# A change to a kernel

A Trainium2 kernel in Tile. Each change is traced through the code before it is run; then its result is given, and at the end why.

## The inputs

From the reference program:

~~~python
D_MODEL = 1024
BATCH = 1
SEQ = 512
DEPTH = 1
HEAD_DIM = 64
NSA_HEADS = D_MODEL // (2 * HEAD_DIM)
NSA_KV_GROUPS = max(1, NSA_HEADS // 4)
NSA_HPG = NSA_HEADS // NSA_KV_GROUPS
NSA_CMP_LEN = 32
NSA_CMP_STRIDE = 16
NSA_CMP_HID = 128
NSA_SEL_BLOCK = 64
NSA_SEL_TOP = 16
NSA_WINDOW = 512
NSA_Q_CHUNK = 64
MOBA_HEADS = D_MODEL // (2 * HEAD_DIM)
MOBA_BLOCK = 256
MOBA_TOP = 3
MOBA_Q_CHUNK = 32
N_EXPERTS = 32
TOP_K = 4
D_FF = 1024
SWIGLU_LIMIT = 7.0
SWIGLU_ALPHA = 1.702
MOE_BLOCK = 128
EPS = 1e-6
NEG = -1e30
FORCE_SCORE = 1e4
NSA_W = NSA_HEADS * HEAD_DIM
NSA_KV_W = NSA_KV_GROUPS * HEAD_DIM
MOBA_W = MOBA_HEADS * HEAD_DIM
MIX_W = NSA_W + MOBA_W
IN_WIDTHS = (NSA_W, NSA_KV_W, NSA_KV_W, NSA_KV_W, NSA_KV_W, NSA_KV_W, NSA_KV_W,
             3 * NSA_HEADS, MOBA_W, MOBA_W, MOBA_W)
IN_W = sum(IN_WIDTHS)
kernel_name = 'hybrid_nsa_moba_moe_block'
_gather_blocks = jax.vmap(jax.vmap(lambda blocks, idx: blocks[idx]))
_drawn_inputs = setup_inputs
def setup_inputs(seed: int = 0) -> dict:
    key = jax.random.key(seed)
    ks = jax.random.split(key, 21)
    n = jax.random.normal
    f32 = jnp.float32
    D = D_MODEL
    return {
        'x': n(ks[0], (BATCH, SEQ, D), f32),
        'c': n(ks[1], (BATCH, D), f32),
        'ada_w': n(ks[2], (DEPTH, D, 6 * D), f32) * (0.5 * D ** -0.5),
        'ada_b': n(ks[3], (DEPTH, 6 * D), f32) * 0.01,
        'ln1_g': 1.0 + 0.01 * n(ks[4], (DEPTH, D), f32),
        'ln2_g': 1.0 + 0.01 * n(ks[5], (DEPTH, D), f32),
        'w_in': n(ks[6], (DEPTH, D, IN_W), f32) * D ** -0.5,
        'nsa_q_gain': 1.0 + 0.01 * n(ks[7], (DEPTH, HEAD_DIM), f32),
        'nsa_k_gain': 1.0 + 0.01 * n(ks[8], (DEPTH, HEAD_DIM), f32),
        'nsa_cmp_pos': 0.1 * n(ks[9], (DEPTH, 2, NSA_CMP_LEN, HEAD_DIM), f32),
        'nsa_cmp_w1': n(ks[10], (DEPTH, 2, NSA_CMP_LEN * HEAD_DIM, NSA_CMP_HID), f32) * (NSA_CMP_LEN * HEAD_DIM) ** -0.5,
        'nsa_cmp_w2': n(ks[11], (DEPTH, 2, NSA_CMP_HID, HEAD_DIM), f32) * NSA_CMP_HID ** -0.5,
        'moba_q_gain': 1.0 + 0.01 * n(ks[12], (DEPTH, HEAD_DIM), f32),
        'moba_k_gain': 1.0 + 0.01 * n(ks[13], (DEPTH, HEAD_DIM), f32),
        'w_out': n(ks[14], (DEPTH, MIX_W, D), f32) * MIX_W ** -0.5,
        'router_w': n(ks[15], (DEPTH, D, N_EXPERTS), f32) * D ** -0.5,
        'router_b': 0.01 * n(ks[16], (DEPTH, N_EXPERTS), f32),
        'exp_w1': n(ks[17], (DEPTH, N_EXPERTS, D, 2 * D_FF), f32) * D ** -0.5,
        'exp_b1': 0.01 * n(ks[18], (DEPTH, N_EXPERTS, 2 * D_FF), f32),
        'exp_w2': n(ks[19], (DEPTH, N_EXPERTS, D_FF, D), f32) * D_FF ** -0.5,
        'exp_b2': 0.01 * n(ks[20], (DEPTH, N_EXPERTS, D), f32),
    }
def setup_inputs(seed=0):
    import zlib
    import numpy as np
    out = dict(_drawn_inputs(seed))
    spreads = {}
    factors = {'ada_b': 3.58,
     'ln1_g': 8.0,
     'ln2_g': 4.694,
     'nsa_q_gain': 8.0,
     'nsa_k_gain': 8.0,
     'nsa_cmp_pos': 4.675,
     'moba_q_gain': 8.0,
     'moba_k_gain': 8.0,
     'router_b': 4.72,
     'exp_b1': 24.57,
     'exp_b2': 64.0}
    for name, (base, spread) in spreads.items():
        noise = np.random.default_rng([zlib.crc32(name.encode()), seed]).standard_normal(out[name].shape)
        drawn = base * np.exp(spread * noise) if base else spread * noise
        out[name] = jnp.asarray(drawn.astype(out[name].dtype))
    for name, factor in factors.items():
        out[name] = (out[name] * factor).astype(out[name].dtype)
    return out
~~~

## The kernel

This version passes the check below. Parts that the changes do not touch are left out, as marked.

~~~python
import itertools
from contextlib import ExitStack
import concourse.bass as bass
import concourse.tile as tile
from concourse import mybir
from concourse.masks import make_identity
from concourse._compat import with_exitstack
F32 = mybir.dt.float32
F32R = mybir.dt.float32r
BF = mybir.dt.bfloat16
I32 = mybir.dt.int32
AF = mybir.ActivationFunctionType
ALU = mybir.AluOpType
AX = mybir.AxisListType
PSUM = bass.MemoryType.PSUM
P = 128
S = 512
NT = S // P
D = 1024
KD = D // P
DH = 64
NE = 32
EPS = 1e-6
NEG = -1e30
NONE = -3e38
ALPHA = 1.702
RAW_BUFS = 6
POOL_LO = (2, 14, 22)
LOAD_AHEAD = 3
MOD_W = 256
WY_BUFS = 2
W_BUFS = 5
B2_AT = 2
EARLY = 1
ZCP = 4
PTB = 4
UNITS = ((0, 1), (1, 1), (2, 2), (4, 2), (6, 2))
@with_exitstack
def block_kernel(ctx, tc, x, c, ada_w, ada_b, ln1_g, ln2_g, w_in, nsa_q_gain, nsa_k_gain, nsa_cmp_pos,
# ... lines 40 to 42 left out
    V, A, G, T = nc.vector, nc.scalar, nc.gpsimd, nc.tensor
    psz = ctx.enter_context(tc.tile_pool(name="psz", bufs=3, space=PSUM))
    psd = ctx.enter_context(tc.tile_pool(name="psd", bufs=1, space=PSUM))
    big = itertools.cycle([psz, psz, psz, psd])
    psm = ctx.enter_context(tc.tile_pool(name="psm", bufs=2, space=PSUM))
    psc = ctx.enter_context(tc.tile_pool(name="psc", bufs=2, space=PSUM))
    cst = ctx.enter_context(tc.tile_pool(name="cst", bufs=1))
    rawp = ctx.enter_context(tc.tile_pool(name="rawp", bufs=RAW_BUFS))
    raw_pools = itertools.repeat(rawp)
    def load_raw(src_aps, name, pool=None):
        r = (pool or next(raw_pools)).tile([P, 2048], F32, tag="raw", name=name)
        for dst, src in src_aps(r):
            nc.sync.dma_start(dst, src)
        return r
    wp = ctx.enter_context(tc.tile_pool(name="wp", bufs=W_BUFS))
    def split(r, n=2048, h=1024, eng=itertools.repeat(nc.vector), lows=None, piece=1024):
        parts = []
        for o in range(0, n, h):
            w = min(h, n - o)
            hi = next(w_pools).tile([P, 1024], F32R, tag="w", name="whi")
            lo = next(w_pools).tile([P, 1024], F32R, tag="w", name="wlo") if lows is None else lows[:, o:o + w]
            e = next(eng)
            for p in range(0, w, piece):
                q = min(p + piece, w)
                A.copy(hi[:, p:q], r[:, o + p:o + q])
                e.tensor_sub(lo[:, p:q], r[:, o + p:o + q], hi[:, p:q].bitcast(F32))
            parts.append((hi, lo))
        return parts
    def mm3(o, lhi, llo, rhi, rlo, start, stop, **kw):
        T.matmul(o, lhi, rhi, start=start, stop=False, **kw)
        T.matmul(o, lhi, rlo, start=False, stop=False, **kw)
        T.matmul(o, llo, rhi, start=False, stop=stop, **kw)
    ident = cst.tile([P, P], F32, name="ident")
    make_identity(nc, ident)
    mhalf = cst.tile([P, 32], F32, name="mhalf")
    G.memset(mhalf, -0.5)
    piota = cst.tile([P, 1], F32, name="piota")
    G.iota(piota, pattern=[[0, 1]], base=0, channel_multiplier=1, allow_small_or_imprecise_dtypes=True)
    siota = cst.tile([P, P], F32, name="siota")
    G.iota(siota, pattern=[[1, P]], base=0, channel_multiplier=0, allow_small_or_imprecise_dtypes=True)
    g2row = cst.tile([P, D], F32, name="g2row")
    def rsqrt(o, ssum, inv_n, tmp):
        p, n = ssum.shape
        V.tensor_scalar(tmp, ssum, inv_n, EPS, op0=ALU.mult, op1=ALU.add)
        G.tensor_tensor(o, tmp, mhalf[:p, :n], op=ALU.pow)
    rowp = ctx.enter_context(tc.tile_pool(name="rowp", bufs=1))
    g1row = rowp.tile([P, D], F32, tag="row", name="g1row")
    right = ctx.enter_context(ExitStack())
    left = ctx.enter_context(ExitStack())
    attc = left.enter_context(tc.tile_pool(name="attc", bufs=1))
    vrow = attc.tile([32, P], F32, name="vrow")
# ... lines 94 to 98 left out
    vcol = attc.tile([P, 32], F32, name="vcol")
    ccol, ln1c, abc = vcol[:, 0:8], vcol[:, 8:16], vcol[:, 16:32]
    zpool = left.enter_context(tc.tile_pool(name="zpool", bufs=1))
    qnT = zpool.tile([P, 4, S], F32, name="qnT")
    qmT = zpool.tile([P, 4, S], F32, name="qmT")
    kmT = zpool.tile([P, 4, S], F32, name="kmT")
    knT = zpool.tile([P, 2, S], F32, name="knT")
    vsel = zpool.tile([P, NT, 128], F32, name="vsel")
    vwin = zpool.tile([P, NT, 128], F32, name="vwin")
    vmob = zpool.tile([P, NT, 512], F32, name="vmob")
    gate3 = zpool.tile([P, NT, 24], F32, name="gate3")
    kcT = zpool.tile([P, 64], F32, name="kcT")
    kvT = zpool.tile([P, 2, 2, 264], F32, name="kvT")
    pcT = zpool.tile([P, 2, S], F32, name="pcT")
    vcpad = zpool.tile([P, 2, 4, 64], F32, name="vcpad")
    cond = attc.tile([P, KD], F32, name="cond")
    ones = attc.tile([P, P], F32, name="ones")
    V.memset(ones, 1.0)
    def mod_row(n, dst, pool, psum):
# ... lines 118 to 120 left out
        am = pool.tile([P, 512], F32, tag="am", name="am")
        G.memset(am, 0.0)
        nc.sync.dma_start(am[0:1, :], ada_b[0:1, 512 * n:512 * n + 512])
        for p in range(0, 512, MOD_W):
            for k in range(KD):
                c0 = 512 * (k % 4) + p
                V.scalar_tensor_tensor(am[:, p:p + MOD_W], rr[k // 4][:, c0:c0 + MOD_W], cond[:, k:k + 1],
                                       am[:, p:p + MOD_W], op0=ALU.mult, op1=ALU.add)
        pr = psum.tile([P, 512], F32, tag="ps", name="prow")
        T.matmul(pr, ones, am, start=True, stop=True)
        A.copy(dst[:, 512 * (n % 2):512 * (n % 2) + 512], pr)
    early = left.enter_context(tc.tile_pool(name="early", bufs=2))
    heads = [(qnT[:, j, :], knT[:, b, :], s, j + 4 * s, 3 * (j + 4 * s) + 1 + b)
             for j in range(4) for b in range(2) for s in range(2)]
    heads += [(qmT[:, m, :], kmT[:, m, :], s, 2 * m + s, None) for m in range(4) for s in range(2)]
    states = []
    def scores(ap=None):
        if len(states) == len(heads):
            return
        qT, kT, s, h, gsrc = heads[len(states)]
        sm = early.tile([P, 4, 4], F32, tag="sm", name="sm", bufs=4)
        if ap is None:
            pr = kvT.rearrange("p a b c -> p (a b c)")[:, :1024]
        else:
            pr = wp.tile([P, 1024], F32, tag="w", name="pr")
        pr1 = (next(pr1_pools) or ap).tile([P, 256], F32, tag="pr1", name="pr1")
        tiles = [pr[:, 0:128], pr1, pr[:, 128:512], pr[:, 512:1024]]
        for i in range(NT):
            n = P * (i + 1)
            ps = (psc if ap is None else next(score_pools)).tile([P, 512], F32, tag="ps", name="ps")
            T.matmul(ps[:, :n], qT[64 * s:64 * s + 64, P * i:P * i + P], kT[64 * s:64 * s + 64, :n],
                     start=True, stop=True)
            sb = (early if ap is None else next(sb_pools) or ap).tile([P, 512], F32, tag="sb", name="sb")
            V.tensor_tensor_reduce(sb[:, :n], ps[:, :n], dtile[:, 384 - P * i:512],
                                   scale=-0.125 * 2.0 ** -(h + 1), scalar=-NEG,
                                   op0=ALU.add, op1=ALU.min, accum_out=sm[:, 0, i:i + 1])
            A.activation(tiles[i], sb[:, :n], AF.Exp, scale=-1.0, bias=sm[:, 0, i:i + 1],
                         accum_out=sm[:, 1, i:i + 1])
        V.reciprocal(sm[:, 2, :], sm[:, 1, :])
        for i in range(NT):
            G.tensor_scalar(tiles[i], tiles[i], sm[:, 2, i:i + 1],
                            1.0 if gsrc is None else gate3[:, i, gsrc:gsrc + 1], op0=ALU.mult, op1=ALU.mult)
        states.append(tiles)
    score_pools = itertools.cycle([psc, psc, psd])
    sb_pools = itertools.cycle([early, early, None, None])
    pr1_pools = itertools.cycle([early, early, None, None])
    with ExitStack() as zc:
        hp = zc.enter_context(tc.tile_pool(name="hp", bufs=1))
        wz = zc.enter_context(tc.tile_pool(name="wz", bufs=1))
        w_pools = itertools.cycle([wp] * W_BUFS + [wz])
        rawz = zc.enter_context(tc.tile_pool(name="rawz", bufs=1))
        raw_pools = itertools.cycle([rawz] + [rawp] * RAW_BUFS)
        hw = zc.enter_context(tc.tile_pool(name="hw", bufs=2))
        pvt = psm.tile([P, 32], F32, tag="ps", name="pvt")
        T.transpose(pvt, vrow, ident[:32, :32])
        V.tensor_copy(vcol, pvt)
        ce = hp.tile([P, KD], F32, name="ce")
        V.tensor_scalar(ce, ccol, -80.0, None, op0=ALU.max)
        A.activation(ce, ce, AF.Exp, scale=-1.0)
        V.tensor_scalar(ce, ce, 1.0, None, op0=ALU.add)
        V.reciprocal(ce, ce)
        V.tensor_mul(cond, ccol, ce)
        selcol = hp.tile([P, 1], F32, name="selcol")
# ... lines 184 to 187 left out
        hhi = hp.tile([P, KD, S], F32R, name="hhi")
        hlo = hp.tile([P, KD, S], F32R, name="hlo")
        ss = hp.tile([P, 3, NT], F32, name="ss")
        for t in range(NT):
            xt = x_raw[t // 2][:, D * (t % 2):D * (t % 2) + D]
            A.activation(hlo[:, 2 * t:2 * t + 2, :].rearrange("p a b -> p (a b)"), xt, AF.Square,
                         accum_out=ss[:, 0, t:t + 1])
            rsqrt(ss[:, 2, t:t + 1], ss[:, 0, t:t + 1], 1.0 / D, ss[:, 1, t:t + 1])
            V.tensor_scalar(xt, xt, ss[:, 2, t:t + 1], None, op0=ALU.mult)
            for h in range(2):
                pt = next(big).tile([P, 4, P], F32, tag="ps", name="pxT")
# ... lines 199 to 201 left out
        modc = hp.tile([P, 2, KD], F32, name="modc")
        a1c = hp.tile([P, KD], F32, name="a1c")
        def h_loads(k0, nk):
            n = 128 * nk
            src = [ada_w[0, :, D * j + 128 * k0:D * j + 128 * k0 + n].rearrange("(k p) f -> p k f", p=P)
                   for j in range(2)]
            if nk == 1:
                r = load_raw(lambda r: [(r[:, 1024 * j:1024 * j + 1024].rearrange("p (k f) -> p k f", k=8), src[j])
                                        for j in range(2)], f"ada_{k0}")
                return [r[:, 1024 * j:1024 * j + 1024].rearrange("p (k f) -> p k f", k=8) for j in range(2)]
            return [load_raw(lambda r: [(r.rearrange("p (k f) -> p k f", k=8), src[j])], f"ada{j}_{k0}")
                    .rearrange("p (k f) -> p k f", k=8) for j in range(2)]
        def h_unit(k0, nk, rr):
            n = 128 * nk
            pm = psm.tile([P, 2, n], F32, tag="ps", name="pada")
# ... lines 217 to 221 left out
            am = hw.tile([P, 2, 256], F32, tag="am", name="am")
            V.tensor_copy(am[:, :, :n], pm)
            pc = psm.tile([P, 2, nk], F32, tag="ps", name="pc")
            for j in range(2):
                for m in range(nk):
                    T.matmul(pc[:, j, m:m + 1], am[:, j, 128 * m:128 * m + 128], selcol, start=True, stop=True)
            mc = modc[:, :, k0:k0 + nk]
            V.tensor_add(mc, pc, abc.rearrange("p (j k) -> p j k", j=2)[:, :, k0:k0 + nk])
            V.scalar_tensor_tensor(a1c[:, k0:k0 + nk], mc[:, 1], 1.0, ln1c[:, k0:k0 + nk],
                                   op0=ALU.add, op1=ALU.mult)
            for k in range(k0, k0 + nk):
                xk = xT[k // 4][:, k % 4, :]
                A.activation(xk, xk, AF.Identity, scale=a1c[:, k:k + 1], bias=modc[:, 0, k:k + 1])
                V.tensor_copy(hhi[:, k, :], xk)
                V.tensor_sub(hlo[:, k, :], xk, hhi[:, k, :].bitcast(F32))
        def zgroup(c0, n, post, mid=None):
            ps = [next(big).tile([P, 512], F32, tag="ps", name=f"pz{t}") for t in range(NT)]
# ... lines 239 to 242 left out
            for kk in range(2):
                parts = split(raw[kk], 4 * n, 2 * n)
                for t in range(NT):
                    for j in range(4):
                        zmm(ps, t, 4 * kk + j, n, parts[j // 2], j % 2)
                    if kk == 1:
                        post(t, ps[t])
                if kk == 0 and mid is not None:
                    mid()
        def zmm(ps, t, k, n, part, j):
            cs = slice(n * j, n * j + n)
            mm3(ps[t][:, :n], hhi[:, k, P * t:P * t + P], hlo[:, k, P * t:P * t + P],
                part[0][:, cs], part[1][:, cs], k == 0, k == KD - 1)
        dtile = attc.tile([P, 512], F32, name="dtile")
        G.iota(dtile, pattern=[[8, 512]], base=-8 * 384, channel_multiplier=-8, allow_small_or_imprecise_dtypes=True)
        G.affine_select(dtile, dtile, pattern=[[-1, 512]], base=384, channel_multiplier=1,
                        compare_op=ALU.is_ge, fill=NEG)
        dcmp = attc.tile([P, NT, 32], F32, name="dcmp")
        G.iota(dcmp, pattern=[[-1024, NT], [128, 32]], base=124, channel_multiplier=-8,
               allow_small_or_imprecise_dtypes=True)
        G.affine_select(dcmp, dcmp, pattern=[[128, NT], [-16, 32]], base=-31, channel_multiplier=1,
                        compare_op=ALU.is_ge, fill=NEG)
        valid0 = attc.tile([P, 1], F32, name="valid0")
        V.tensor_scalar(valid0, piota, 31.0, None, op0=ALU.is_ge)
        slope = attc.tile([P, 8, 32], F32, name="slope")
# ... lines 268 to 270 left out
        gr = hp.tile([4, P], F32, name="gr")
        gq = hp.tile([P, 8], F32, name="gq")
        def load_gains():
            V.tensor_copy(gr[:, 64:128], gr[:, 0:64])
            pg = psm.tile([P, 4], F32, tag="ps", name="pg")
            T.transpose(pg, gr, ident[:4, :4])
            gains = hp.tile([P, 4], F32, name="gains")
# ... lines 278 to 280 left out
            for j in range(4):
                for s in range(2):
                    sl = slice(64 * s, 64 * s + 64)
                    V.tensor_scalar(gq[sl, j:j + 1], gains[sl, 0:1], float(2 ** (j + 1 + 4 * s)), None, op0=ALU.mult)
                    V.tensor_scalar(gq[sl, 4 + j:5 + j], gains[sl, 2:3], float(2 ** (2 * j + s + 1)), None, op0=ALU.mult)
        def zfirst(post, post2):
            ps = [next(big).tile([P, 512], F32, tag="ps", name=f"pz{t}") for t in range(NT)]
            ps2 = [psc.tile([P, 2, 256], F32, tag="ps", name=f"pz2{t}") for t in range(2)]
            raws = {}
            def loads(u):
                if u < len(UNITS):
                    k0, nk = UNITS[u]
                    raws[u] = h_loads(k0, nk), load_raw(lambda r: [
                        (r[:, :768 * nk].rearrange("p (k f) -> p k f", k=nk),
                         w_in[0, 128 * k0:128 * k0 + 128 * nk, 0:768].rearrange("(k p) f -> p k f", p=P))],
                        f"win0_{k0}")
# ... lines 297 to 301 left out
            for u, (k0, nk) in enumerate(UNITS):
                parts = split(raws[u][1], 768 * nk, 768, eng=itertools.repeat(G if u == 0 else V))
                loads(u + 2)
                if k0 == 4:
                    load_gains()
                if u + 1 < len(UNITS):
                    h_unit(*UNITS[u + 1], raws[u + 1][0])
                for j, t in itertools.product(range(nk), range(NT)):
                    k = k0 + j
                    ht = (hhi[:, k, P * t:P * t + P], hlo[:, k, P * t:P * t + P])
                    hi, lo = parts[j]
                    mm3(ps[t], *ht, hi[:, :512], lo[:, :512], k == 0, k == KD - 1)
                    mm3(ps2[t // 2][:, t % 2], *ht, hi[:, 512:768], lo[:, 512:768],
                        k == 0 and t % 2 == 0, k == KD - 1 and t % 2 == 1, skip_group_check=True)
                    if k == KD - 1:
                        post(t, ps[t])
# ... lines 318 to 320 left out
        def evac(src, n):
            z = hw.tile([P, 512], F32, tag="zcp", name="zcp", bufs=ZCP)
            A.copy(z[:, :n], src)
            return z
        def headnorm(ps, nh):
            sq = hw.tile([P, 512], F32, tag="hsq", name="hsq")
            ssh = hw.tile([P, 8], F32, tag="hss", name="hss")
            tmp = hw.tile([P, 8], F32, tag="htm", name="htm")
            rr = hw.tile([P, 8], F32, tag="hrr", name="hrr")
            A.activation(sq[:, :64 * nh], ps, AF.Square)
            V.tensor_reduce(ssh[:, :nh], sq[:, :64 * nh].rearrange("p (h d) -> p h d", d=64), axis=AX.X, op=ALU.add)
            rsqrt(rr[:, :nh], ssh[:, :nh], 1.0 / DH, tmp[:, :nh])
            return rr
        def to_T(dst, zn, gcol, t, npair):
            pt = psm.tile([P, npair, P], F32, tag="ps", name="pqT")
            for j in range(npair):
                T.transpose(pt[:, j, :], zn[:, P * j:P * j + P], ident)
            if gcol is None:
                A.copy(dst[:, :, P * t:P * t + P], pt)
            else:
                V.tensor_mul(dst[:, :, P * t:P * t + P], pt, gcol[:, :, None].to_broadcast([P, npair, P]))
        def post_nq(t, ps):
            z = evac(ps, 512)
            rr = headnorm(ps, 8)
            zn = hw.tile([P, 512], F32, tag="zn", name="zn")
            for s in range(2):
                V.tensor_mul(zn.rearrange("p (j s d) -> p s j d", j=4, s=2)[:, s],
                             z[:, 256 * s:256 * s + 256].rearrange("p (j d) -> p j d", d=64),
                             rr[:, 4 * s:4 * s + 4][:, :, None].to_broadcast([P, 4, 64]))
            to_T(qnT, zn, gq[:, 0:4], t, 4)
        def norm_T(dst, src, ps, gcol, t, npair):
            rr = headnorm(ps, 2 * npair)
            zn = hw.tile([P, 512], F32, tag="zn", name="zn")
            V.tensor_mul(zn[:, :128 * npair].rearrange("p (h d) -> p h d", d=64),
                         src.rearrange("p (h d) -> p h d", d=64),
                         rr[:, :2 * npair][:, :, None].to_broadcast([P, 2 * npair, 64]))
            to_T(dst, zn, gcol, t, npair)
        G.memset(kvT, 0.0)
        def post_kc(t, ps):
            z = evac(ps, 256)
            pk = psm.tile([P, 2, 2, 64], F32, tag="ps", name="pk")
            for w in range(2):
                for g in range(2):
                    for par in range(2):
                        T.matmul(pk[64 * par:64 * par + 64, w, g, :],
                                 z[:, 128 * w + 64 * g:128 * w + 64 * g + 64],
                                 ident[:, par::2], start=True, stop=True)
            A.copy(kvT[:, :, :, 64 * t:64 * t + 64], pk)
        def post_ks(t, ps):
            z = evac(ps[:, :256], 256)
            V.tensor_copy(vsel[:, t, :], z[:, 128:256])
            norm_T(knT[:, 0:1, :], z[:, 0:128], ps[:, 0:128], None, t, 1)
        def post_kw(t, ps):
            z = evac(ps[:, :280], 280)
            V.tensor_copy(vwin[:, t, :], z[:, 128:256])
            norm_T(knT[:, 1:2, :], z[:, 0:128], ps[:, 0:128], None, t, 1)
            ge = hw.tile([P, 24], F32, tag="ge", name="ge")
            V.tensor_scalar(ge, z[:, 256:280], -80.0, None, op0=ALU.max)
            A.activation(ge, ge, AF.Exp, scale=-1.0)
            V.tensor_scalar(ge, ge, 1.0, None, op0=ALU.add)
            V.reciprocal(gate3[:, t, :], ge)
        def post_mob(dst, gcol):
            def f(t, ps):
                z = evac(ps, 512)
                norm_T(dst, z, ps, gcol, t, 4)
            return f
        def post_vm(t, ps):
            A.copy(vmob[:, t, :], ps)
# ... lines 389 to 392 left out
        with tc.tile_pool(name="cmpp", bufs=1) as cp:
            pos = cp.tile([P, 2, 16], F32, name="pos")
            posr = hw.tile([P, 512], F32, tag="am", name="am")[0:32, 0:P]
            nc.sync.dma_start(posr, nsa_cmp_pos[0].rearrange("w (m r) d -> (w m) (r d)", r=2))
            ppr = psc.tile([P, 32], F32, tag="ps", name="ppr")
            T.transpose(ppr, posr, ident[:32, :32])
            V.tensor_copy(pos.rearrange("p w m -> p (w m)"), ppr)
            w2 = cp.tile([P, 2, 64], F32, name="cw2")
            nc.sync.dma_start(w2, nsa_cmp_w2[0].rearrange("w h d -> h w d"))
            bmask = cp.tile([P, 4], F32, name="bmask")
# ... lines 403 to 405 left out
            for w in range(2):
# ... lines 407 to 409 left out
                for g in range(2):
                    base = kvT[:, w, g, :]
                    src = bass.AP(tensor=base.tensor, offset=base.offset, ap=[list(base.ap[0]), [1, 16], [8, 32]])
                    V.tensor_add(fl[:, :, g, :], src, pos[:, w, :, None].to_broadcast([P, 16, 32]))
                ph = psc.tile([P, 64], F32, tag="ps", name="ph")
# ... lines 415 to 417 left out
                u = cp.tile([P, 64], F32, tag="gu", name="gu", bufs=2)
                v = cp.tile([P, 64], F32, tag="gv", name="gv", bufs=2)
                hid = cp.tile([P, 64], F32, tag="gh", name="gh", bufs=2)
                c0 = 0.7978845608028654
                A.activation(u, ph, AF.Square)
                V.tensor_scalar(u, u, c0 * 0.044715, c0, op0=ALU.mult, op1=ALU.add)
                V.tensor_mul(u, u, ph)
                A.activation(v, u, AF.Tanh)
                V.tensor_scalar(v, v, 1.0, 0.5, op0=ALU.add, op1=ALU.mult)
                V.tensor_mul(hid, v, ph)
                if w == 0:
                    pkc = psc.tile([64, 64], F32, tag="ps", name="pkc")
                    T.matmul(pkc, hid, w2[:, 0, :], start=True, stop=True)
                    sq = cp.tile([64, 64], F32, name="ksq")
                    s1 = cp.tile([64, 1], F32, name="ks1")
                    s2 = cp.tile([64, 1], F32, name="ks2")
                    s3 = cp.tile([64, 1], F32, name="ks3")
                    A.activation(sq, pkc, AF.Square, accum_out=s1)
                    rsqrt(s3, s1, 1.0 / DH, s2)
                    kcn = cp.tile([64, 128], F32, name="kcn")
                    V.memset(kcn, 0.0)
                    for g in range(2):
                        V.tensor_scalar(kcn[32 * g:32 * g + 32, 64 * g:64 * g + 64], pkc[32 * g:32 * g + 32, :],
                                        s3[32 * g:32 * g + 32, :], None, op0=ALU.mult)
                    pkT = psc.tile([P, 64], F32, tag="ps", name="pkT")
                    T.transpose(pkT, kcn, ident[:64, :64])
                    A.copy(kcT, pkT)
                else:
                    for g in range(2):
                        hr = cp.tile([P, 4, 32], F32, tag="hr", name="hr")
                        V.tensor_copy(hr, hid[:, None, 32 * g:32 * g + 32].to_broadcast([P, 4, 32]))
                        pv = psc.tile([P, 64], F32, tag="ps", name="pvc")
                        T.matmul(pv, hr.rearrange("p a n -> p (a n)"), w2[:, 1, :], start=True, stop=True)
                        for j in range(4):
                            V.tensor_scalar(vcpad[:, g, j, :], pv, bmask[:, j:j + 1], None, op0=ALU.mult)
        with tc.tile_pool(name="cb", bufs=2) as cb:
            for ii in range(2):
                ps = psc.tile([P, 2, 8, 32], F32, tag="ps", name="psc")
                for i in range(2):
                    for j in range(4):
                        T.matmul(ps[:, i, 2 * j:2 * j + 2].rearrange("p s n -> p (s n)"),
                                 qnT[:, j, P * (2 * ii + i):P * (2 * ii + i) + P], kcT, start=True, stop=True)
                sc = kmT[:, 2 + ii].rearrange("p (i h n) -> p i h n", i=2, h=8)
                mx = cb.tile([P, 2, 8], F32, tag="mx", name="mx")
# ... lines 462 to 464 left out
                V.tensor_mul(sc, sc, slope[:, None, :, :].to_broadcast([P, 2, 8, 32]))
                A.activation(sc, sc, AF.Exp)
                V.tensor_reduce(mx, sc, axis=AX.X, op=ALU.add)
                V.reciprocal(mx, mx)
                for i in range(2):
                    V.tensor_mul(mx[:, i].rearrange("p (j s) -> p j s", s=2), mx[:, i].rearrange("p (j s) -> p j s", s=2),
                                 gate3[:, 2 * ii + i, :].rearrange("p (s j b) -> p j s b", s=2, j=4)[:, :, :, 0])
                if ii == 0:
                    V.tensor_scalar(mx[:, 0], mx[:, 0], valid0, None, op0=ALU.mult)
                pc = kmT[:, ii].rearrange("p (i s j n) -> p i s j n", i=2, s=2, j=4)
                pt = psc.tile([P, 2, 2, P], F32, tag="ps", name="ppc")
# ... lines 476 to 485 left out
        for _ in range(EARLY):
            scores()
        zgroup(2328, 512, post_vm)
    raw_pools = itertools.repeat(rawp)
    wo_raw = []
    for cc in range(4):
        def aps(r):
            rv = r.rearrange("p (k f) -> p k f", k=2)
            if cc < 2:
                return [(rv[64 * s:64 * s + 64],
                         w_out[0, 256 * s + 128 * cc:256 * s + 128 * cc + 128, :]
                         .rearrange("(k d) f -> d k f", d=64)) for s in range(2)]
            return [(rv, w_out[0, 256 * cc:256 * cc + 256, :].rearrange("(k p) f -> p k f", p=P))]
        wo_raw.append(load_raw(aps, f"wo{cc}"))
        for q in range(4):
            G.tensor_mul(wo_raw[-1][:, 512 * q:512 * q + 512], wo_raw[-1][:, 512 * q:512 * q + 512],
                         g1row[:, 512 * (q % 2):512 * (q % 2) + 512])
    oTp = right.enter_context(tc.tile_pool(name="oTp", bufs=1, side="right"))
    ohi = oTp.tile([P, 8, S], F32R, name="ohi")
    olo = oTp.tile([P, 8, S], F32R, name="olo")
    a2row = oTp.tile([P, D], F32, name="a2row")
    sh2row = oTp.tile([P, D], F32, name="sh2row")
    OFF = (0, 512, 896, 1152)
    with ExitStack() as ac:
        ap = ac.enter_context(tc.tile_pool(name="ap", bufs=2))
        ap1 = ac.enter_context(tc.tile_pool(name="ap1", bufs=1))
        def weights(st):
            tiles = st
            PT = ap.tile([P, 1280], F32, tag="PT", name="PT", bufs=PTB)
            seq = [(j, i) for j in range(NT) for i in range(j, NT)]
            for b0 in range(0, 10, 4):
                blk = seq[b0:b0 + 4]
                pt = psz.tile([P, 512], F32, tag="ps", name="pp")
                for q, (j, i) in enumerate(blk):
                    T.transpose(pt[:, P * q:P * q + P], tiles[i][:, P * j:P * j + P], ident)
                w = P * len(blk)
                if b0 == 4:
                    V.tensor_copy(PT[:, P * b0:P * b0 + w], pt[:, :w])
                else:
                    A.copy(PT[:, P * b0:P * b0 + w], pt[:, :w])
            return PT
        order = iter(range(len(heads)))
        def next_weights():
            n = next(order)
            while len(states) < min(n + 1, len(heads)):
                scores(ap)
            return weights(states[n])
        def pv(po, vt, first, last):
            PT = [next_weights() for _ in range(2)]
            for j in range(NT):
                for s in range(2):
                    T.matmul(po[64 * s:64 * s + 64, P * j:512], vt(s, j), PT[s][:, OFF[j]:OFF[j] + 512 - P * j],
                             start=first and j == 0, stop=last and j == NT - 1, skip_group_check=True)
        def finish(po, pair):
            A.copy(ohi[:, pair, :], po)
            V.tensor_sub(olo[:, pair, :], po, ohi[:, pair, :].bitcast(F32))
        for j in range(4):
            po = psm.tile([P, S], F32, tag="ps", name="po")
            for b, vt in enumerate((vsel, vwin)):
                pv(po, lambda s, t: vt[:, t, 64 * s:64 * s + 64], b == 0, False)
            for s in range(2):
                T.matmul(po[64 * s:64 * s + 64, :], vcpad[:, s, j, :], pcT[:, s, :], start=False, stop=True,
                         skip_group_check=True)
            finish(po, j)
            mod_row((8, 9, 6, 7)[j], a2row if j < 2 else sh2row, ap1, psz)
        ln2row = load_raw(lambda r: [(r[:, :D], ln2_g[0:1, :].to_broadcast([P, D]))], "ln2row")
        V.scalar_tensor_tensor(a2row, a2row, 1.0, ln2row[:, :D], op0=ALU.add, op1=ALU.mult)
        b2s = rowp.tile([P, D], F32R, tag="row", name="b2s")
        b2r = load_raw(lambda r: [(r[32 * q:32 * q + 32, :D], exp_b2[0]) for q in range(4)], "b2r")
# ... lines 555 to 559 left out
        for m in range(4):
            po = psm.tile([P, S], F32, tag="ps", name="po")
            pv(po, lambda s, t: vmob[:, t, 128 * m + 64 * s:128 * m + 64 * s + 64], True, True)
            finish(po, 4 + m)
    w_pools = itertools.cycle([wp] * W_BUFS)
    def split_wo(c):
        return split(wo_raw[c], lows=next(raw_pools).tile([P, 2048], F32R, tag="raw", name=f"wol{c}"), piece=512)
    wo = [split_wo(c) for c in range(2)]
    left.close()
    mp = ctx.enter_context(tc.tile_pool(name="mp", bufs=1))
    whx = ctx.enter_context(tc.tile_pool(name="whx", bufs=3))
    rawx = ctx.enter_context(tc.tile_pool(name="rawx", bufs=1))
    raw_pools = itertools.cycle([rawx] + [rawp] * 6)
    w_pools = itertools.cycle([wp] + [whx] * 3 + [wp] * (W_BUFS - 1))
    wo += [split_wo(c) for c in (2, 3)]
    h2hi = mp.tile([P, NT, D], F32R, name="h2hi")
    h2lo = mp.tile([P, NT, D], F32R, name="h2lo")
    mask = mp.tile([P, NT, NE], BF, name="mask")
    pos_e = mp.tile([P, NT, NE], F32, name="pos_e")
    aux = mp.tile([P, NT, NE, 4], F32R, name="aux")
    gatef = mp.tile([P, NT, NE], F32, name="gatef")
    over = mp.tile([P, 3, NE], F32, name="over")
    shift = mp.tile([P, 3, NE], F32, name="shift")
    slot = mp.tile([P, 3, NE], F32, name="slot")
    nblk = mp.tile([P, 1], I32, name="nblk")
    it = mp.tile([P, 1], F32, name="it")
    biasr = mp.tile([P, 1024], F32R, name="biasr")
    bsel = mp.tile([P, 2, NE], F32R, name="bsel")
    for v in range(2):
        V.tensor_add(bsel[:, v, :], ident[:, 32 * v:32 * v + 32], ident[:, 64 + 32 * v:96 + 32 * v])
    def bias(col, e_sel):
        return e_sel[col // 1024], biasr[:, col % 1024:col % 1024 + 512]
    out_rows = out.rearrange("b s d -> (b s) d")
    def add_b2(t, pool):
        pg = psm.tile([P, P], F32, tag="ps", name="pgT")
        g4 = pool.tile([P, 4, NE], F32, tag="g4", name="g4", bufs=1)
        G.tensor_copy(g4, gatef[:, t, None, :].to_broadcast([P, 4, NE]))
        T.transpose(pg, g4.rearrange("p q e -> p (q e)"), ident)
        gh = mp.tile([P, P], F32R, tag="gh", name="gh")
        gT = mp.tile([P, P], F32R, tag="gT", name="gT")
# ... lines 600 to 602 left out
        ys = pool.tile([P, D], F32, tag="ys", name="ys", bufs=1)
        for h in range(2):
            hs = slice(512 * h, 512 * h + 512)
            pb = psm.tile([P, 512], F32, tag="ps", name="pb2")
            T.matmul(pb, gT, b2s[:, hs], start=True, stop=True)
            A.copy(ys[:, hs], pb)
        G.dma_start(out_rows[P * t:P * t + P, :], ys, accum_op=ALU.add)
    with ExitStack() as oc:
        op = oc.enter_context(tc.tile_pool(name="op", bufs=2))
        op1 = oc.enter_context(tc.tile_pool(name="op1", bufs=1))
        rw = op1.tile([P, KD, NE], F32, name="rw")
        nc.scalar.dma_start(rw, router_w[0].rearrange("(k p) e -> p k e", p=P))
        rbrow = op1.tile([P, NE], F32, name="rbrow")
        nc.scalar.dma_start(rbrow, router_b[0:1, :].to_broadcast([P, NE]))
        stack4 = op1.tile([P, NE], F32, name="stack4")
        V.tensor_reduce(stack4, ident.rearrange("p (j e) -> p e j", j=4), axis=AX.X, op=ALU.add)
        onesf = op1.tile([P, NE], F32, name="onesf")
        V.memset(onesf, 1.0)
        toki = op1.tile([P, NT], F32, name="toki")
        for t in range(NT):
            V.tensor_scalar(toki[:, t:t + 1], piota, float(P * t), None, op0=ALU.add)
        onesb = op1.tile([P, P], BF, name="onesb")
        onesn = op1.tile([P, P], BF, name="onesn")
        trib = op1.tile([P, P], BF, name="trib")
        trin = op1.tile([P, P], BF, name="trin")
        tri2 = op1.tile([P, P], BF, name="tri2")
        tileb = op1.tile([P, NT, NE], BF, name="tileb")
        V.memset(onesb, 1.0)
        V.memset(onesn, -1.0)
        for w, m in ((trib, 1.0), (trin, -1.0), (tri2, 2.0)):
            V.tensor_scalar(w, siota, piota, m, op0=ALU.is_gt, op1=ALU.mult)
        for t in range(NT):
            V.memset(tileb[:, t], float(t))
        def router_weights():
            pv2 = psm.tile([P, 2, KD], F32, tag="ps", name="pv2")
            for v, row in enumerate((a2row, sh2row)):
                for k in range(KD):
                    T.matmul(pv2[:, v, k:k + 1], row[0:1, P * k:P * k + P], onesf[0:1, 0:1], start=True, stop=True)
            colv = op1.tile([P, 2, KD], F32, name="colv")
            V.tensor_copy(colv, pv2)
            pcr = psm.tile([P, NE], F32, tag="ps", name="pcr")
            for k in range(KD):
                T.matmul(pcr, colv[:, 1, k:k + 1].to_broadcast([P, P]), rw[:, k, :], start=(k == 0), stop=(k == KD - 1))
            V.tensor_add(rbrow, rbrow, pcr)
            V.tensor_mul(rw, rw, colv[:, 0, :][:, :, None].to_broadcast([P, KD, NE]))
        def tail(t, ps):
            xt = op.tile([P, D], F32, tag="xt2", name="xt2")
            nc.scalar.dma_start(xt, x[0, P * t:P * t + P, :])
            xm = op.tile([P, D], F32, tag="xm", name="xm")
            st = op.tile([P, 4], F32, tag="st2", name="st2")
            pt = [psc.tile([P, 4, P], F32, tag="ps", name="ph2") for _ in range(2)]
            hT = op.tile([P, KD, P], F32, tag="h2T", name="h2T", bufs=1)
# ... lines 655 to 661 left out
            pl = psm.tile([P, P], F32, tag="ps", name="pl")
# ... lines 663 to 666 left out
            ls = op.tile([P, P], F32, tag="ls", name="ls")
            A.copy(ls, pl)
            pl2 = psm.tile([P, NE], F32, tag="ps", name="pl2")
            T.matmul(pl2, ls, stack4, start=True, stop=True)
            A.activation(xt, xm, AF.Square, accum_out=st[:, 0:1])
            rsqrt(st[:, 2:3], st[:, 0:1], 1.0 / D, st[:, 1:2])
            lg = op.tile([P, NE + 4], F32, tag="lg", name="lg")
            G.memset(lg[:, NE:], NONE)
            V.scalar_tensor_tensor(lg[:, 0:NE], pl2, st[:, 2:3], rbrow, op0=ALU.mult, op1=ALU.add)
            V.scalar_tensor_tensor(xt, xm, st[:, 2:3], a2row, op0=ALU.mult, op1=ALU.mult)
            (G if t < 3 else V).tensor_add(xt, xt, sh2row)
            A.copy(h2hi[:, t, :], xt)
            G.tensor_sub(h2lo[:, t, :], xt, h2hi[:, t, :].bitcast(F32))
            m8 = op.tile([P, 8], F32, tag="m8", name="m8")
            V.max(m8, lg[:, 0:NE])
            w = op.tile([P, NE + 4], F32, tag="rtw", name="rtw")
            sm = op.tile([P, 2], F32, tag="rts", name="rts")
            G.tensor_scalar(sm[:, 0:1], m8[:, 0:1], -1.0, None, op0=ALU.mult)
            V.memset(m8[:, 4:8], NONE)
            V.match_replace(out=w, in_to_replace=m8, in_values=lg, imm_value=-NONE)
            V.tensor_tensor(mask[:, t, :], w[:, 0:NE], lg[:, 0:NE], op=ALU.not_equal)
            A.activation(w[:, 0:NE], lg[:, 0:NE], AF.Exp, bias=sm[:, 0:1])
            V.scalar_tensor_tensor(w[:, 0:NE], w[:, 0:NE], 1.0, mask[:, t, :], op0=ALU.mult, op1=ALU.mult,
                                   accum_out=sm[:, 1:2])
            V.reciprocal(sm[:, 1:2], sm[:, 1:2])
            V.tensor_scalar(gatef[:, t, :], w[:, 0:NE], sm[:, 1:2], None, op0=ALU.mult)
            V.tensor_copy(aux[:, t, :, 0], toki[:, t:t + 1].to_broadcast([P, NE]))
            V.tensor_copy(aux[:, t, :, 1], gatef[:, t, :])
            V.tensor_sub(aux[:, t, :, 2], gatef[:, t, :], aux[:, t, :, 1].bitcast(F32))
            V.tensor_scalar(aux[:, t, :, 3], mask[:, t, :], 0.0, None, op0=ALU.mult)
        br = rawp.tile([P, 2048], F32, tag="raw", name="braw")
        for s in range(2):
            for v in range(2):
                b0 = 64 * s + 32 * v
                nc.sync.dma_start(br[b0:b0 + 32, 0:1024], exp_b1[0, :, 1024 * v:1024 * v + 1024])
            V.tensor_scalar(br[b0:b0 + 32, 0:1024], br[b0:b0 + 32, 0:1024], 1.0, None, op0=ALU.add)
        for q in range(0, 1024, 512):
            bh = op1.tile([P, 512], F32R, tag="bh", name="bh")
# ... lines 705 to 707 left out
        def project(ps, parts, cc, t, h_first):
            order = [(j, h) for j in range(2) for h in range(2)]
            if h_first:
                order = [(j, h) for h in range(2) for j in range(2)]
            for j, h in order:
                k = 2 * cc + j
                mm3(ps[h], ohi[:, k, P * t:P * t + P], olo[:, k, P * t:P * t + P],
                    parts[j][0][:, 512 * h:512 * h + 512], parts[j][1][:, 512 * h:512 * h + 512], k == 0, k == 7)
        for t in range(NT):
            ps = [next(big).tile([P, 512], F32, tag="ps", name=f"pw{t}") for _ in range(2)]
# ... lines 718 to 722 left out
        pp = psm.tile([P, 1 + 2 * NT, NE], F32, tag="ps", name="ppos")
        po, pd = pp[:, 1:1 + NT], pp[:, 1 + NT:]
        def count(dst, w, m):
            T.matmul(dst, w, m, start=False, stop=True, skip_group_check=True)
        T.matmul(po, trib, onesb, start=True, stop=False, skip_group_check=True)
        count(po, onesb, tileb)
# ... lines 729 to 740 left out
        cnt = op1.tile([P, NE], F32, name="cnt")
# ... lines 742 to 751 left out
    why = ex.enter_context(tc.tile_pool(name="why", bufs=WY_BUFS))
    xp = ex.enter_context(tc.tile_pool(name="xp", bufs=2))
    ep = ex.enter_context(tc.tile_pool(name="ep", bufs=2))
    def act_half(pu, pool):
        gm = pool.tile([P, 512], F32, tag="gm", name="gm")
        lc = pool.tile([P, 512], F32, tag="lc", name="lc")
        sg = pool.tile([P, 512], F32, tag="sg", name="sg")
        V.tensor_scalar(gm, pu[0], 7.0, None, op0=ALU.min)
        A.activation(sg, gm, AF.Silu, scale=ALPHA)
        V.tensor_scalar(lc, pu[1], 8.0, -6.0, op0=ALU.min, op1=ALU.max)
        G.tensor_mul(lc, lc, sg)
        return lc
    def act_T(lc):
        pt = psm.tile([P, 4, P], F32, tag="ps", name="pat")
        for j in range(4):
            T.transpose(pt[:, j, :], lc[:, P * j:P * j + P], ident)
        return pt
    def emit(py, gcol, icol, pool):
        ys = pool.tile([P, D], F32, tag="ys", name="ys", bufs=1)
        for n in range(2):
            V.scalar_tensor_tensor(ys[:, 512 * n:512 * n + 512], py[n], gcol,
                                   g2row[:, 512 * n:512 * n + 512], op0=ALU.mult, op1=ALU.mult)
        G.indirect_dma_start(out=out_rows, out_offset=bass.IndirectOffsetOnAxis(ap=icol, axis=0),
                             in_=ys, in_offset=None, compute_op=ALU.add, bounds_check=S - 1, oob_is_err=True)
    def prep(pair):
        e0 = 2 * pair
        oh = xp.tile([P, NT, 2, P], F32R, tag="oh", name="oh", bufs=1)
        info = xp.tile([P, 2, 4], F32, tag="info", name="info")
        idx = xp.tile([P, 2], I32, tag="idx", name="idx")
        XT = xp.tile([P, KD, 2, 2 * P], F32R, tag="XT", name="XT")
        def slots():
            for t in range(NT):
                V.tensor_tensor(oh[:, t], siota[:, None, :].to_broadcast([P, 2, P]),
                                pos_e[:, t, e0:e0 + 2][:, :, None].to_broadcast([P, 2, P]), op=ALU.is_equal)
        def infos():
            pi = psm.tile([P, 2, 4], F32, tag="ps", name="pi")
            for q in range(2):
                for t in range(NT):
                    T.matmul(pi[:, q, :], oh[:, t, q, :], aux[:, t, e0 + q, :], start=(t == 0), stop=(t == NT - 1))
            V.tensor_copy(info, pi)
            V.tensor_copy(idx, info[:, :, 0])
            V.tensor_add(info[:, :, 3], info[:, :, 1], info[:, :, 2])
        def gather(k):
            pt = psm.tile([P, 2, 2 * P], F32, tag="ps", name="pxt")
            for v, h in enumerate((h2hi, h2lo)):
                for t in range(NT):
                    T.matmul(pt[:, v, :], h[:, t, P * k:P * k + P], oh[:, t].rearrange("p q s -> p (q s)"),
                             start=(t == 0), stop=(t == NT - 1))
            A.copy(XT[:, k], pt)
        return [slots] + [lambda k=k: gather(k) for k in range(KD)] + [infos], (XT, info, idx)
    def w_src(i):
        e, c = divmod(i, 12)
        if c < 8:
            h, g, kk = c // 4, (c // 2) % 2, c % 2
            c0 = 1024 * g + 512 * h
            return lambda r: [(r.rearrange("p (k f) -> p k f", k=4),
                               exp_w1[0, e, 512 * kk:512 * kk + 512, c0:c0 + 512].rearrange("(k p) f -> p k f", p=P))]
        r0 = 256 * (c - 8)
        return lambda r: [(r.rearrange("p (k f) -> p k f", k=2),
                           exp_w2[0, e, r0:r0 + 256, :].rearrange("(k p) f -> p k f", p=P))]
    lo_engines = itertools.cycle([G if i in POOL_LO else V for i in range(24)])
    raws, chunks = {}, {}
    def load(i):
        if i < 12 * NE and i not in raws and i not in chunks:
            raws[i] = load_raw(w_src(i), f"w{i}")
    def ready(i):
        for a in range(LOAD_AHEAD):
            load(i + a)
        if i in raws:
            chunks[i] = split(raws.pop(i), eng=lo_engines)
# ... lines 822 to 827 left out
    for e in range(NE):
# ... lines 829 to 834 left out
        for c in range(12):
# ... lines 836 to 839 left out
            if c < 8:
                h, g, kk = c // 4, (c // 2) % 2, c % 2
                if c % 4 == 0:
                    pu = [next(big).tile([P, 512], F32, tag="ps", name="pu") for _ in range(2)]
# ... lines 844 to 853 left out
            else:
                if c == 8:
                    py = [psc.tile([P, 512], F32, tag="ps", name="py") for _ in range(2)]
# ... lines 857 to 871 left out
            if c in (5, 8):
                pt = act_T(lc)
                ahi = ep.tile([P, 4, P], F32R, tag="ahi", name="ahi")
                alo = ep.tile([P, 4, P], F32R, tag="alo", name="alo")
# ... lines 876 to 880 left out
        late.append(lambda py=py, info=info, idx=idx, q=q: emit(py, info[:, q, 3:4], idx[:, q:q + 1], ep))
# ... lines 882 to 886 left out
    ov = ctx.enter_context(tc.tile_pool(name="ov", bufs=1))
    nv = nc.values_load(nblk[0:1, 0:1], min_val=0, max_val=15)
    with tc.For_i(0, nv, 1):
        m = ov.tile([P, 3, NE], F32, name="m")
        junk = ov.tile([P, 3, NE], F32, name="junk")
        V.scalar_tensor_tensor(m, slot, it, over, op0=ALU.is_equal, op1=ALU.mult)
        V.tensor_scalar(it, it, 1.0, None, op0=ALU.add)
        sums = ov.tile([P, 2], F32, name="sums")
        V.scalar_tensor_tensor(junk, m, 1.0, shift, op0=ALU.mult, op1=ALU.mult, accum_out=sums[:, 0:1])
        V.scalar_tensor_tensor(junk, m, 1.0, siota[:, None, 0:NE].to_broadcast([P, 3, NE]), op0=ALU.mult, op1=ALU.mult, accum_out=sums[:, 1:2])
        ei = ov.tile([P, 1], I32, name="ei")
        V.tensor_copy(ei, sums[:, 1:2])
        oe = ov.tile([P, NE], F32, name="oe")
        V.tensor_reduce(oe, m.rearrange("p b e -> p e b"), axis=AX.X, op=ALU.add)
        tmp = ov.tile([P, NT, NE], F32, name="tmpo")
        ptok = ov.tile([P, NT], F32, name="ptok")
        inf = ov.tile([P, NT, 2], F32, name="inf")
        V.tensor_mul(tmp, pos_e, oe[:, None, :].to_broadcast([P, NT, NE]))
        V.tensor_reduce(ptok, tmp, axis=AX.X, op=ALU.add)
# ... lines 906 to 908 left out
        oh = ov.tile([P, NT, P], F32R, name="oho")
# ... lines 910 to 912 left out
        ohf = ov.tile([P, NT, P], F32, name="ohf")
        V.tensor_copy(ohf, oh.bitcast(F32))
        pi = psm.tile([P, 2], F32, tag="ps", name="pio")
        for t in range(NT):
            T.matmul(pi, ohf[:, t, :], inf[:, t, :], start=(t == 0), stop=(t == NT - 1))
        info = ov.tile([P, 2], F32, name="infoo")
        V.tensor_copy(info, pi)
        idx = ov.tile([P, 1], I32, name="idxo")
        V.tensor_copy(idx, info[:, 0:1])
        bcol = ov.tile([P, NE], F32, name="bcol")
        bsum = ov.tile([P, 2], F32, name="bsum")
        bcr = ov.tile([P, 2], F32R, name="bcr")
# ... lines 925 to 929 left out
        XT = ov.tile([P, KD, P], F32, name="XTo")
        for k in range(KD):
            pt = psm.tile([P, P], F32, tag="ps", name="pxto")
# ... lines 933 to 940 left out
        py = [psc.tile([P, 512], F32, tag="ps", name="pyo") for _ in range(2)]
        for h in range(2):
            pu = [next(big).tile([P, 512], F32, tag="ps", name="puo") for _ in range(2)]
# ... lines 944 to 954 left out
            aT = ov.tile([P, 4, P], F32, name="aTo")
# ... lines 956 to 966 left out
_INS = ["x", "c", "ada_w", "ada_b", "ln1_g", "ln2_g", "w_in", "nsa_q_gain", "nsa_k_gain", "nsa_cmp_pos",
        "nsa_cmp_w1", "nsa_cmp_w2", "moba_q_gain", "moba_k_gain", "w_out", "router_w", "router_b", "exp_w1",
        "exp_b1", "exp_w2", "exp_b2"]
_OUTS = [((1, 512, 1024), "float32")]
def kernel(**inputs):
# ... lines 972 to 978 left out
    for name in _INS:
        a = _np.ascontiguousarray(inputs[name])
        arrays[f"in_{name}_dram"] = a
        args.append(nc.dram_tensor(f"in_{name}_dram", a.shape, _mybir.dt.from_np(a.dtype), kind="ExternalInput").ap())
    for i, (shape, dtype) in enumerate(_OUTS):
        dt = _mybir.dt.from_np(_np.dtype(dtype))
        args.append(nc.dram_tensor(f"out_{i}_dram", shape, dt, kind="ExternalOutput").ap())
# ... lines 986 to 990 left out
~~~

## The check

Each version is built for the chip and then run in the instruction-level simulator with its race detector on. The run must end, and the outputs must be finite and agree with the reference within bounds. A version can fail by a data race, a semaphore race, a deadlock, NaN or inf, wrong values, a read of memory that it has not written, or a refusal by the build. The simulator fills memory that was never written with NaN and refuses most reads of bytes that still belong to an earlier tile. Tile gives a tile its slot at its first write; tiles of one tag take their slots in the order in which the code first writes them, while other ready work may be reordered; a deadlock over slots is found when the kernel is built. The race detector takes semaphore waits and drains, with what follows from them, as order. Queue order serves between TensorE's matmuls and transposes, except in the row-tile case below; on another engine it does not order a compute instruction's write after an earlier compute instruction's read, whatever the distance. It also counts as data races, when nothing orders them, two engines on one PSUM bank and 32-partition quadrant, reads included; two matmuls from different row tiles of one tiling mode into one bank and quadrant; and two Pool instructions in which different Q7 cores both read or both write the same 16 partitions, the cores being counted from each operand's start partition. A wait on an engine's compute instruction covers its earlier compute instructions. Most reads of SBUF or PSUM bytes last written under another tensor's name are refused, padding included.

## Change 1, to the kernel above

~~~diff
--- before.py
+++ after.py
@@ -135,33 +135,40 @@
     heads += [(qmT[:, m, :], kmT[:, m, :], s, 2 * m + s, None) for m in range(4) for s in range(2)]
     states = []
     def scores(ap=None):
-        if len(states) == len(heads):
+        pair = heads[len(states):len(states) + 2]
+        if not pair:
             return
-        qT, kT, s, h, gsrc = heads[len(states)]
-        sm = early.tile([P, 4, 4], F32, tag="sm", name="sm", bufs=4)
-        if ap is None:
-            pr = kvT.rearrange("p a b c -> p (a b c)")[:, :1024]
-        else:
-            pr = wp.tile([P, 1024], F32, tag="w", name="pr")
-        pr1 = (next(pr1_pools) or ap).tile([P, 256], F32, tag="pr1", name="pr1")
-        tiles = [pr[:, 0:128], pr1, pr[:, 128:512], pr[:, 512:1024]]
+        sms, tiles = [], []
+        for s in range(2):
+            sms.append(early.tile([P, 4, 4], F32, tag="sm", name="sm", bufs=6))
+            if ap is not None:
+                pr = wp.tile([P, 1024], F32, tag="w", name="pr")
+            elif s == 0:
+                pr = kvT.rearrange("p a b c -> p (a b c)")[:, :1024]
+            else:
+                pr = early.tile([P, 1024], F32, tag="pre", name="pre", bufs=1)
+            pr1 = (next(pr1_pools) or ap).tile([P, 256], F32, tag="pr1", name="pr1")
+            tiles.append([pr[:, 0:128], pr1, pr[:, 128:512], pr[:, 512:1024]])
         for i in range(NT):
             n = P * (i + 1)
-            ps = (psc if ap is None else next(score_pools)).tile([P, 512], F32, tag="ps", name="ps")
-            T.matmul(ps[:, :n], qT[64 * s:64 * s + 64, P * i:P * i + P], kT[64 * s:64 * s + 64, :n],
-                     start=True, stop=True)
-            sb = (early if ap is None else next(sb_pools) or ap).tile([P, 512], F32, tag="sb", name="sb")
-            V.tensor_tensor_reduce(sb[:, :n], ps[:, :n], dtile[:, 384 - P * i:512],
-                                   scale=-0.125 * 2.0 ** -(h + 1), scalar=-NEG,
-                                   op0=ALU.add, op1=ALU.min, accum_out=sm[:, 0, i:i + 1])
-            A.activation(tiles[i], sb[:, :n], AF.Exp, scale=-1.0, bias=sm[:, 0, i:i + 1],
-                         accum_out=sm[:, 1, i:i + 1])
-        V.reciprocal(sm[:, 2, :], sm[:, 1, :])
-        for i in range(NT):
-            G.tensor_scalar(tiles[i], tiles[i], sm[:, 2, i:i + 1],
-                            1.0 if gsrc is None else gate3[:, i, gsrc:gsrc + 1], op0=ALU.mult, op1=ALU.mult)
-        states.append(tiles)
-    score_pools = itertools.cycle([psc, psc, psd])
+            ps = [(psc if ap is None else next(score_pools)).tile([P, 512], F32, tag="ps", name="ps") for _ in range(2)]
+            for (qT, kT, s, _, _), p in zip(pair, ps):
+                T.matmul(p[:, :n], qT[64 * s:64 * s + 64, P * i:P * i + P], kT[64 * s:64 * s + 64, :n],
+                         start=True, stop=True)
+            for (_, _, s, h, _), p, sm in zip(pair, ps, sms):
+                sb = (early if ap is None else next(sb_pools) or ap).tile([P, 512], F32, tag="sb", name="sb")
+                V.tensor_tensor_reduce(sb[:, :n], p[:, :n], dtile[:, 384 - P * i:512],
+                                       scale=-0.125 * 2.0 ** -(h + 1), scalar=-NEG,
+                                       op0=ALU.add, op1=ALU.min, accum_out=sm[:, 0, i:i + 1])
+                A.activation(tiles[s][i], sb[:, :n], AF.Exp, scale=-1.0, bias=sm[:, 0, i:i + 1],
+                             accum_out=sm[:, 1, i:i + 1])
+        for (_, _, s, _, gsrc), sm in zip(pair, sms):
+            V.reciprocal(sm[:, 2, :], sm[:, 1, :])
+            for i in range(NT):
+                G.tensor_scalar(tiles[s][i], tiles[s][i], sm[:, 2, i:i + 1],
+                                1.0 if gsrc is None else gate3[:, i, gsrc:gsrc + 1], op0=ALU.mult, op1=ALU.mult)
+        states.extend(tiles)
+    score_pools = itertools.cycle([psc, psc, psd, psz])
     sb_pools = itertools.cycle([early, early, None, None])
     pr1_pools = itertools.cycle([early, early, None, None])
     with ExitStack() as zc:
~~~

### Trace

**Step 1. The diff, hunk by hunk (one hunk, in `scores`).**
- `pair = heads[len(states):len(states) + 2]`: two heads per call.
- `sm` in `early`: two per call, `bufs` 4 to 6.
- `pr`: two `wp` tiles of tag "w" per late call. The early call uses `kvT` for s=0 and a new tile "pre" ([P,1024] F32, bufs=1) in `early` for s=1.
- `pr1`: two per call through `pr1_pools`.
- `ps`: two PSUM tiles per i, with two matmuls back to back on partitions 0–63 and 64–127.
- `sb`, reduce and Exp: once per head per i, indexed `tiles[s][i]`.
- Reciprocal and the Pool scaling: once per head; then `states.extend(tiles)`.
- `score_pools` gains `psz`.

**Step 2. Does `tiles[s]` match the head?** `s` is the innermost loop of both lists in `heads`. There are 16 + 8 = 24 heads, and `len(states)` runs 0, 2, …, 22. Each pair is therefore (s=0, s=1) with the same `qT` and `kT`.

`next_weights` with EARLY=1 starts at 2 states:
- n=0 and n=1 call nothing.
- n=2 needs 3 states, so `scores(ap)` runs and gives 4. n=3 calls nothing.
- n=22 gives 24 states.

`states[n]` is still head n, with its own `h` and `gsrc`.

**Step 3. Row tiles and PSUM banks.** The two matmuls read partitions 0–63 and 64–127, which are different row tiles. The Trainium skill, "PSUM — Partial Sum Buffer", says these must not use one bank together. Each gets its own tile `p` of 512 fp32, which is one bank.

Early call: both tiles come from `psc` (bufs=2). At i=0 both slots fill. At i=1 each new tile waits for the release of a slot, which follows the VectorE read, which follows the earlier matmul. A bank that changes row tile is ordered through that read.

Late calls: 8 tiles per call over a cycle of 4 give (psc, psc), (psd, psz), (psc, psc), (psd, psz). No pair needs two slots of `psd`. Each score tile is read only by `tensor_tensor_reduce` on VectorE, so no second engine reads it.

**Step 4. Can `psz` jam?** In the attention block `psz` (3 slots, tag "ps") also serves `pp` in `weights` and `prow` in `mod_row`. All are [P,512] F32. A score tile's only reader is the reduce, which comes before any later `psz` tile in code order. Earlier `pp` tiles are freed by their copies into `PT`.

`PT` has 4 slots, freed by the matmuls of `pv`, and two are used per `pv`. Every release precedes the later allocation in code order.

**Step 5. `pr1` slots.** Tag "pr1" has 2 slots in `early` and 2 in `ap`.
- Heads 0 and 1 take `early`. In the early call `ap` is None, and the first two cycle values are `early`, so `.tile` is valid.
- Heads 2 and 3 take `ap`; heads 4 and 5 take `early`.
- Heads 4 and 5 need `weights` of heads 0 and 1 done, and those come earlier in code.
- The last pair, heads 22 and 23, takes `ap` after heads 18 and 19.

Nothing waits on later code.

**Step 6. `sb` and `sm` slots.** In the early call, `early if ap is None else …` gives 8 `sb` tiles over 2 slots. Each is freed by its Exp, which needs the destination slot: `kvT`, "pre", or `pr1`. All of these are free at that point. Later calls alternate early, early, ap, ap.

`sm` has two live per call against 6 slots. The Pool scaling frees them.

**Step 7. `wp` slots.** Each late call first-writes head s=0's `pr` (Exp at i=0) and then head s=1's `pr`. Both stay live until their transposes. The old code held one new `pr` per call, freed by its own `weights`. The new code needs two of 5 slots at once.

Who else holds tag "w" in `wp`? The splits of `zgroup(2328, …)` are freed by that group's matmuls, which come before attention in code. `split_wo` comes after attention, so its tiles are written later in tag order. Lines 555–559 and 118–120 are not printed. The printed lines show no long holder of four slots, so two fit.

**Step 8. Is "pre" written before it is read?** Exp writes `pr[:, 0:128]` at i=0 (n=128), `pr1` at i=1 (256), `pr[:, 128:512]` at i=2 (384) and `pr[:, 512:1024]` at i=3 (512). The widths match n. `weights` reads `tiles[i][:, P*j:P*j+P]` for j ≤ i, which lies inside the written range. `sm[:, 0]`, `sm[:, 1]` and `sm[:, 2]` are each written before their reads, and `sm[:, 3]` is never read.

The early head 1 reads `qnT[64:128, 0]`, `knT[64:128, 0]` and `gate3`. All are written by the post functions before `scores()` runs.

**Step 9. Engine neighbours.** The Pool scaling runs in place on full 128-partition tiles starting at partition 0, so each core keeps its own 16 partitions. VectorE's SBUF inputs start at partition 0, with one PSUM input. Operand forms are unchanged. No waits are removed, because Tile derives them from the accesses.

**Step 10. SBUF space.** `early` grows by 4096 bytes for "pre" plus two `sm` slots of 64 bytes each (possibly padded), about 4.2 KiB per partition. It lives from before `zc` until `left.close()`.

Printed holders during the compress phase, in KiB:

| Pool | Contents | KiB |
|---|---|---|
| `cst` | ident 0.5, mhalf, piota, siota 0.5, g2row 4 | about 5.2 |
| `rawp` | 6 × 8 | 48 |
| `wp` | 5 × 4 | 20 |
| `rowp` | | 4 |
| `attc` | 0.5 + 0.13 + 0.03 + 0.5 + 2 + 0.5 + 1 | about 4.7 |
| `zpool` | 8 + 8 + 8 + 4 + 2 + 2 + 8 + 0.4 + 0.25 + 4.1 + 4 + 2 | 50.8 |
| old `early` | sm 0.25, pr1 2, sb 4 | 6.3 |
| `hp` | hhi 16, hlo 16, small tiles | about 33 |
| `wz` | | 4 |
| `rawz` | | 8 |
| `hw` | am 4, zcp 8, hsq 4, zn 4, small tiles | about 20.5 |

The sum is about 204.5 KiB. `cmpp` adds w2 0.5, gu/gv/gh 1.5, ksq 0.25, kcn 0.5, hr 0.5 and pos 0.13, about 3.5 KiB. That gives about 208 KiB, if `fl` lives elsewhere; its allocation is not printed.

**Step 11. The sum in bytes.**
- cst 5252; rawp 49152; wp 20480; rowp 4096
- attc 512 + 128 + 32 + 512 + 2048 + 512 + 4 + 1024 = 4772
- zpool 24576 + 4096 + 4096 + 8192 + 384 + 256 + 4224 + 4096 + 2048 = 51968
- early 256 + 2048 + 4096 = 6400
- hp 32768 + 32 + 4 + 48 + 64 + 32 + 512 + 32 + 16 = 33508
- wz 4096; rawz 8192
- hw 4096 + 8192 + 4096 + 4096 + 192 + 192 = 20864

The running total is 208780. `cmpp` adds 128 + 512 + 16 + 1536 + 256 + 12 + 512 + 512 = 3484, which gives 212264.

The Trainium skill, "SBUF — State Buffer", gives about 208 KiB usable, which is 212992 bytes. The passing version fits with at most about 700 bytes spare, before padding and unprinted tiles. This agrees with its reuse of `kvT` and `kmT` as scratch.

The change adds 4096 + 128 = 4224 bytes, for a total of 216488, about 3500 over. Even without `cmpp`, 208780 + 4224 = 213004 exceeds 212992 by 12 bytes. `early` is open through all of `zc`, so its reservation overlaps `hw` and `cmpp`.

**Step 12. Weighing.** Indices, banks, slot order and first writes close cleanly in steps 2–9. The space sum does not close. The printed tiles alone pass the limit once "pre" joins `early`, and unprinted tiles or padding only add to it. The remaining doubt is that the limit is stated as approximate. This fault is met at build time, before any run. The forecast is a refusal for lack of SBUF space, likely when `hw` or `cmpp` is placed.

Verdict before the run: the build refuses it (chance of passing: 10 in 100).

### Result

The version was refused by the build.

~~~text
ValueError: Not enough space for pool "hw" with 20.375 kb per partition, max_allocated=0 in MemoryType.SB. There was 20.09375 kb per partition left
  Pool allocated at kernel.py:180
  line 994, in kernel: block_kernel(tc, *args)
~~~

## Trying a fix

Steps 10 and 11 found this. The 20.375 kb that "hw" asks is step 11's 20864 bytes; 20.09375 kb is left after the added 4224. Room for `cmpp` must return too, so "pre" moves into `wp`, which outlives `zc`, and `sm` returns to four slots.

~~~diff
--- before.py
+++ after.py
@@ -141,5 +141,5 @@
         sms, tiles = [], []
         for s in range(2):
-            sms.append(early.tile([P, 4, 4], F32, tag="sm", name="sm", bufs=6))
+            sms.append(early.tile([P, 4, 4], F32, tag="sm", name="sm", bufs=4))
             if ap is not None:
                 pr = wp.tile([P, 1024], F32, tag="w", name="pr")
@@ -147,5 +147,5 @@
                 pr = kvT.rearrange("p a b c -> p (a b c)")[:, :1024]
             else:
-                pr = early.tile([P, 1024], F32, tag="pre", name="pre", bufs=1)
+                pr = wp.tile([P, 1024], F32, tag="w", name="pre")
             pr1 = (next(pr1_pools) or ap).tile([P, 256], F32, tag="pr1", name="pr1")
             tiles.append([pr[:, 0:128], pr1, pr[:, 128:512], pr[:, 512:1024]])
~~~

`early` returns to its passing size, so `hw` and `cmpp` should fit. The new risk is that "pre" holds one of five `wp` slots through `zgroup(2328, 512, post_vm)`. Each `split` there needs four tiles, and four `wp` slots plus `wz` remain. In attention "pre" and two new `pr` make three. Four `sm` slots cover two pairs. Left-out lines are the remaining doubt. Chance of passing: 88 in 100.

The patched version passed the check.

The run confirms that `hw` and everything placed after it fit, and that "pre" in `wp` does not jam; the patched version was not run on a chip. The patch cures the fault for the check. It gives up one of five `wp` slots until head 1's transposes, and two of six `sm` slots. Neither edit was tested alone, so the need for `bufs=4` is not proven.

## Why change 1 failed

The rule comes from the message: an SBUF pool must fit in what is left per partition when it is placed, beside every pool still open. Before the change, 20576 + 4224 = 24800 bytes were left for `hw` and 3936 after it, which covers the 3484 bytes of `cmpp`'s printed tiles. That margin protected these lines. Restoring `bufs=4` alone would free 128 of the 288 bytes missing (not run).

On a chip. The build refuses this version, so no program exists and nothing reaches a chip.

The trace in hindsight. Step 11 decided it: its `hw` figure of 20864 bytes is the size that the message gives.

Its "exceeds 212992 by 12 bytes" is right as a sum of the printed tiles, but understates the shortfall: the message gives 20864 − 20576 = 288. The other 276 bytes lie in padding, unprinted tiles or the approximate limit taken from the Trainium skill, "SBUF — State Buffer". The spare of "at most about 700 bytes" tightens to at most 3936 − 3484 = 452.

Step 12 left open which of two pools would be refused; the message names `hw`, not `cmpp`.

Step 7 rested on left-out lines for `wp` holders, and step 10 on `fl`. The patched version scores heads 0 and 1 as a pair, keeps the paired `wp` tiles and `psz` in `score_pools`, and passed the check. So `wp` also had room for "pre".

To carry over. When a change adds or enlarges a tile or raises `bufs` in an SBUF pool, add up in bytes every pool open alongside it, in the order the pools open. Find the first one that no longer fits, and allow for padding and unprinted tiles when the margin is small.
